# A change to a kernel

A Trainium2 kernel in Tile for eight cores. Each change is traced through the code before it is run; then its result is given, and at the end why.

## The inputs

From the reference program:

~~~python
D_MODEL = 2048
BATCH = 1
SEQ = 512
DEPTH = 1
GRID_W = 64
CTX_LEN = 256
HG_HEADS = 8
HG_DK = 128
HG_DV = 128
HG_WIDTH = HG_HEADS * HG_DV
HG_CHUNK = 32
ATT_HEADS = 8
ATT_KV_HEADS = 2
HEAD_DIM = 128
ATT_WIDTH = ATT_HEADS * HEAD_DIM
WINDOW = 128
ATT_BLOCK = 128
ROPE_THETA = 10000.0
D_MIX = HG_WIDTH + ATT_WIDTH
HG_COLS = 3 * HG_HEADS * HG_DK + 2 * HG_HEADS * HG_DV
ATT_COLS = (ATT_HEADS + 2 * ATT_KV_HEADS) * HEAD_DIM
IN_COLS = HG_COLS + ATT_COLS
D_FF = ((8 * D_MODEL + 3 * 256 - 1) // (3 * 256)) * 256
N_MOD = 6
RMS_EPS = 1e-6
NEG_INF = -1e30
LB_SLACK = 1.0
kernel_name = "hymba_style_hgrn2_window_gqa_dit_block"
_drawn_inputs = setup_float32
def setup_float32(seed: int = 0) -> dict:
    key = jax.random.key(0)
    ks = jax.random.split(key, 17)
    nrm = lambda k, shape, s: s * jax.random.normal(k, shape, jnp.float32)
    hg_lb = nrm(ks[9], (DEPTH + 1, 2, HG_HEADS * HG_DK), 0.1).at[DEPTH].add(LB_SLACK)
    return {
        "x": nrm(ks[0], (BATCH, SEQ, D_MODEL), 1.0),
        "c": nrm(ks[1], (BATCH, D_MODEL), 1.0),
        "ctx": nrm(ks[2], (BATCH, CTX_LEN, D_MODEL), 1.0),
        "c_ctx": nrm(ks[3], (D_MODEL,), 1.0),
        "w_mod": nrm(ks[4], (DEPTH, D_MODEL, N_MOD * D_MODEL), 0.5 * D_MODEL ** -0.5),
        "b_mod": nrm(ks[5], (DEPTH, N_MOD * D_MODEL), 0.01),
        "norm_mix_g": 1.0 + nrm(ks[6], (DEPTH, D_MODEL), 0.05),
        "norm_ffn_g": 1.0 + nrm(ks[7], (DEPTH, D_MODEL), 0.05),
        "w_in": nrm(ks[8], (DEPTH, D_MODEL, IN_COLS), D_MODEL ** -0.5),
        "hg_lb": hg_lb,
        "hg_norm_g": 1.0 + nrm(ks[10], (DEPTH, HG_DV), 0.05),
        "q_norm_g": 1.0 + nrm(ks[11], (DEPTH, HEAD_DIM), 0.05),
        "k_norm_g": 1.0 + nrm(ks[12], (DEPTH, HEAD_DIM), 0.05),
        "attn_sink": nrm(ks[13], (DEPTH, ATT_HEADS), 1.0),
        "w_out": nrm(ks[14], (DEPTH, D_MIX, D_MODEL), D_MIX ** -0.5),
        "w_gate_up": nrm(ks[15], (DEPTH, D_MODEL, 2 * D_FF), D_MODEL ** -0.5),
        "w_down": nrm(ks[16], (DEPTH, D_FF, D_MODEL), D_FF ** -0.5),
    }
def setup_float32(seed=0):
    import zlib
    import numpy as np
    out = dict(_drawn_inputs(seed))
    spreads = {}
    factors = {'ctx': 4.188,
     'b_mod': 5.477,
     'norm_mix_g': 5.85,
     'norm_ffn_g': 3.647,
     'hg_norm_g': 6.611,
     'q_norm_g': 8.0,
     'k_norm_g': 8.0,
     'attn_sink': 8.0}
    for name, (base, spread) in spreads.items():
        noise = np.random.default_rng([zlib.crc32(name.encode()), seed]).standard_normal(out[name].shape)
        drawn = base * np.exp(spread * noise) if base else spread * noise
        out[name] = __import__('jax').numpy.asarray(drawn.astype(out[name].dtype))
    for name, factor in factors.items():
        out[name] = (out[name] * factor).astype(out[name].dtype)
    return out
def setup_inputs():
    return {k: jnp.asarray(v).astype(jnp.bfloat16) for k, v in setup_float32(0).items()}
~~~

## The kernel

This version passes the check below. Parts that the changes do not touch are left out, as marked.

~~~python
import numpy as np
import concourse.bass as bass
from concourse import mybir
BF = mybir.dt.bfloat16
F32 = mybir.dt.float32
U8 = mybir.dt.uint8
ALU = mybir.AluOpType
ACTF = mybir.ActivationFunctionType
AX = mybir.AxisListType.X
ALL = [list(range(8))]
EPS = 1e-6
def input_shard_spec():
    a = ("core_a", "core_b", "hbm")
    return {
        "ctx": (None, a, None),
        "hg_lb": (None, None, a),
        "attn_sink": (None, a),
        "w_out": (None, None, a),
        "w_down": (None, None, a),
    }
def _rope_table():
    p = np.arange(128)
    inv = 10000.0 ** (-np.arange(32, dtype=np.float64) / 32)
    row = np.stack([2 * n + p // 64 for n in range(4)], 1)[:, :, None] * inv
    col = (p % 64)[:, None] * inv
    parts = [np.cos(row), np.sin(row), -np.sin(row)]
    cparts = [np.cos(col), np.sin(col), -np.sin(col)]
    t = np.concatenate([a.reshape(128, 128) for a in parts] + cparts, 1)
    return np.ascontiguousarray(t.astype(np.float32))
def _ropek_table():
    inv = 10000.0 ** (-np.arange(32, dtype=np.float64) / 32)
    out = np.zeros((8, 96, 2, 2, 2, 32))
    out[:, :, 0] = 1.0
    for r in range(8):
        for p in range(64):
            for b, pos in enumerate((r, p)):
                out[r, p, 0, b, :, :] = np.cos(pos * inv)
                out[r, p, 1, b, 0] = -np.sin(pos * inv)
                out[r, p, 1, b, 1] = np.sin(pos * inv)
    return np.ascontiguousarray(out.reshape(768, 256).astype(np.float32))
def _consts():
    i = np.arange(128)
    s, t = i[:, None], i[None, :]
    same = (s // 64) == (t // 64)
    mf = (same & (s <= t)).astype(np.uint8)
    mb = (same & (s >= t)).astype(np.uint8)
    m = np.concatenate([np.tile(mf, (1, 4)), np.tile(mb, (1, 4))], 1)
    ident = (s == t).astype(np.float32)
    left = np.where(t >= s, 0.0, -1e30)
    right = np.where(t <= s, 0.0, -1e30)
    c = np.concatenate([ident, left, right], 1).astype(np.float32)
    return np.ascontiguousarray(m), np.ascontiguousarray(c)
def kernel(tc, ins, outs):
# ... lines 54 to 67 left out
    wd_d = ins["w_down"][0]
    bmod = ins["b_mod"][0]
    from contextlib import ExitStack
    with ExitStack() as st:
        E = st.enter_context
        big = E(tc.tile_pool(name="big", bufs=1))
        sm = E(tc.tile_pool(name="sm", bufs=1))
        K = 1024
        def B(name, shape, dt, off, **kw):
            return big.tile(shape, dt, name=name, offset=int(off), **kw)
        def R2(name, shape, dt, off):
            return big.tile(shape, dt, name=name, tag="r_" + name, bufs=2, offset=int(off))
        def S2(name, shape, dt):
            return sm.tile(shape, dt, name=name, tag="s_" + name, bufs=2)
# ... lines 82 to 90 left out
        HB = 104 * K
# ... lines 92 to 99 left out
        CG = B("CG", [128, 4, 2, 2, 32], F32, HB + 37 * K)
        SG = B("SG", [128, 4, 2, 2, 32], F32, HB + 39 * K)
# ... lines 102 to 104 left out
        x1g_all = [B("x1ga0", [128, 8, 2, 258], BF, 153 * K), B("x1ga1", [128, 8, 2, 256], BF, 162 * K)]
# ... lines 106 to 109 left out
        wC = B("wC", [128, 16, 256], BF, 8 * K)
# ... lines 111 to 113 left out
        EN = mybir.EngineType
# ... lines 115 to 118 left out
        cc_in = sm.tile([128, 2, 16], BF, name="cc_in")
        nc.scalar.dma_start(cc_in[:, 0, :], ins["c"][0].rearrange("(p j) -> p j", p=128))
        nc.scalar.dma_start(cc_in[:, 1, :], ins["c_ctx"].rearrange("(p j) -> p j", p=128))
        identf = sm.tile([128, 128], F32, name="identf")
        nc.scalar.dma_start(identf[:], cst_d[:, 0:128])
        def wmload(chunk):
            t = big.tile([128, 16, 256], BF, name=f"wm{chunk}", tag="wm", bufs=3, offset=80 * K)
            nc.sync.dma_start(t[:], wmod[:, :, bass.ds(pid * 256 + chunk * 2048, 256)])
            return t
        def wload(g):
            o = pid * 128 + col_src[g]
            dst = Wf[:, g] if g < 2 else Wi[:] if g == 2 else Waq[:] if g == 3 else Wqg[:, g - 4]
            nc.sync.dma_start(dst, win[:, :, bass.ds(o, 128)])
        scr = sm.tile([1, 32], BF, name="scr")
        scr32 = sm.tile([1, 32], F32, name="scr32")
        ngate = [0]
        def gate(ap):
            k_ = ngate[0]
            ngate[0] += 1
            dst = scr if ap.dtype == BF else scr32
            nc.sync.dma_start(dst[0:1, k_:k_ + 1], ap)
# ... lines 140 to 142 left out
        rows = sm.tile([32, 128], BF, name="rows")
# ... lines 144 to 150 left out
        ident = sm.tile([128, 128], BF, name="ident")
        nc.vector.tensor_copy(ident[:], identf[:])
        ones_r = sm.tile([128, 1], BF, name="ones_r")
        nc.vector.memset(ones_r[:], 1.0)
        one_row = sm.tile([1, 128], BF, name="one_row")
        nc.vector.memset(one_row[:], 1.0)
        mhalf = sm.tile([128, 1], F32, name="mhalf")
        nc.vector.memset(mhalf[:], -0.5)
        modall = sm.tile([128, 8, 2, 2, 2], F32, name="modall")
        mymod = sm.tile([128, 2, 2, 2], F32, name="mymod")
        shf_all = sm.tile([128, 8, 2], BF, name="shf_all")
        shf_my = sm.tile([128, 2], BF, name="shf_my")
        ssq_all = [sm.tile([128, 8, 2], F32, name=f"ssqa{h}") for h in range(2)]
        ps1 = E(tc.tile_pool(name="ps1", bufs=1, space=bass.MemoryType.PSUM))
        PB = 2048
        def mm(shape=[128, 512], name="mm"):
            return ps1.tile(shape, F32, name=name, tag="mm", bufs=2, offset=2 * PB)
        def tr(shape, name="tr", dt=BF):
            return ps1.tile(shape, dt, name=name, tag="tr", bufs=2, offset=0)
# ... lines 170 to 174 left out
        S = cc1.sems
        nsem = [0]
        def ag(dst, src, pat, cc=None, sems=None, a2a=False):
            if cc is None:
                sem = S[nsem[0]]
                nsem[0] += 1
                cc = cc1
            else:
                sem = sems.pop(0)
            cc.remote_dma_broadcast_einops(dst, src, remote_sem=sem, **{"rearrange" if a2a else "repeat": pat})
            cc.wait_inc(sem, 16, acquire=[dst])
        def POW(ap, p=128, f=1):
            nc.gpsimd.tensor_tensor(ap, ap, mhalf[0:p, :].broadcast_to((p, f)), op=ALU.pow)
        junk = B("junk", [96, 2048], BF, 36 * K)
        ssx = sm.tile([96, 1], F32, name="ssx")
        nc.scalar.activation(junk[:], xs[:], ACTF.Square, accum_out=ssx[:])
        rx = sm.tile([96, 1], F32, name="rx")
        nc.vector.tensor_scalar(rx[:], ssx[:], 1.0 / 2048, EPS, op0=ALU.mult, op1=ALU.add)
        POW(rx[:], 96)
        sct = sm.tile([128, 2, 16], F32, name="sct")
        nc.scalar.activation(sct[:], cc_in[:], ACTF.Tanh, scale=0.5)
        scc = sm.tile([128, 2, 16], BF, name="scc")
# ... lines 197 to 213 left out
        cols = sm.tile([128, 32], F32, name="cols")
# ... lines 215 to 228 left out
        AB = sm.tile([128, 2, 2], F32, name="AB")
        lbt = sm.tile([128, 4], F32, name="lbt")
# ... lines 231 to 234 left out
        hng = sm.tile([128, 1], F32, name="hng")
# ... lines 236 to 238 left out
        rope = sm.tile([128, 480], F32, name="rope")
        nc.sync.dma_start(rope[:], rope_d[:, :])
        kt = sm.tile([96, 2, 2, 2, 32], F32, name="kt")
        nc.sync.dma_start(kt[:].rearrange("p a b w f -> p (a b w f)"), ropek_d[bass.ds(pid * 96, 96), :])
        gb = sm.tile([128, 2, 128], BF, name="gb")
# ... lines 244 to 249 left out
        msk = sm.tile([128, 2, 512], U8, name="msk")
        nc.sync.dma_start(msk[:], msk_d[:, :].rearrange("p (a b) -> p a b", a=2))
        mbf = sm.tile([128, 2, 128], F32, name="mbf")
        nc.sync.dma_start(mbf[:], cst_d[:, 128:384].rearrange("p (a b) -> p a b", a=2))
        sink = sm.tile([128, 1], BF, name="sink")
        nc.sync.dma_start(sink[:], ins["attn_sink"][0:1, 0:1].broadcast_to((128, 1)))
        wload(4)
        GUC = pid * 704
        def guload(dst, col, n):
            nc.sync.dma_start(dst, wgu_d[:, :, bass.ds(GUC + col, n)])
        nc.gpsimd.memset(scm[:], 0.0)
# ... lines 261 to 269 left out
        gbf = sm.tile([128, 128], F32, name="gbf")
# ... lines 271 to 284 left out
        def modul(dst, src, j, lc, on_act):
            R, h = j // 2, j % 2
            o_ = dst[:, j, :].rearrange("p (r t) -> p r t", r=8)
            if on_act:
                nc.scalar.activation(o_, src[:, :, j, :], ACTF.Identity, scale=modall[:, R, h, 0, lc:lc + 1], bias=modall[:, R, h, 1, lc:lc + 1])
            else:
                nc.vector.tensor_scalar(o_, src[:, :, j, :], modall[:, R, h, 0, lc:lc + 1], modall[:, R, h, 1, lc:lc + 1], op0=ALU.mult, op1=ALU.add)
        with tc.manual_schedule(engines={EN.Activation}):
# ... lines 293 to 297 left out
            for d in range(2):
# ... lines 299 to 303 left out
                for j in range(16):
                    nc.tensor.matmul(fl[:], Wf[:, d, j, :], hTl[:, j, :], start=(j == 0), stop=(j == 15))
                nc.scalar.activation(tt[:, d, 256:768] if d == 0 else tt[:, d, 0:512], fl[:], ACTF.Tanh, scale=0.5)
            for d in range(2):
                nc.scalar.activation(lf[:, d, :], tt[:, d, :], ACTF.Ln, scale=AB[:, 0, d:d + 1], bias=AB[:, 1, d:d + 1])
            for d in range(2):
                nc.vector.tensor_tensor_scan(pc[:, d, 1:769], lf[:, d, :], lf[:, d, :], 0.0, op0=ALU.add, op1=ALU.bypass)
        def rope_mul(src, cg, sg_, n, p):
            ra = R2("ra", [128, 2, 2, 2, 32], F32, 68 * K)
            rb = R2("rb", [128, 2, 2, 2, 32], F32, 70 * K)
            pv = src.rearrange("p q (b w f) -> p q b w f", b=2, w=2)
            nc.vector.tensor_tensor(ra[0:p], pv, cg, op=ALU.mult)
            for w in range(2):
                nc.vector.tensor_tensor(rb[0:p, :, :, w, :], pv[:, :, :, 1 - w, :], sg_[:, :, :, w, :], op=ALU.mult)
            return ra, rb
        pkv = mm([96, 4, 128], name="pkv")
        for j in range(16):
            nc.tensor.matmul(pkv[:].rearrange("p a b -> p (a b)"), hown[:, j, :], Wkv[j // 8][:, j % 8, :], start=(j == 0), stop=(j == 15))
        ssk = sm.tile([96, 2], F32, name="ssk")
# ... lines 323 to 327 left out
        for d in range(2):
            nc.gpsimd.tensor_scalar(tt[:, d, :], tt[:, d, :], -1.0, AB[:, 0, d:d + 1], op0=ALU.add, op1=ALU.mult)
        nsink = sm.tile([128, 2], F32, name="nsink")
        nc.gpsimd.tensor_scalar(nsink[:, 0:1], sink[:], -1.0, None, op0=ALU.mult)
        nc.gpsimd.tensor_copy(nsink[:, 1:2], sink[:])
        mbias = sm.tile([128, 2, 128], BF, name="mbias")
        nc.gpsimd.tensor_copy(mbias[:], mbf[:])
        kvb = B("kvb", [96, 4, 128], BF, HB + 32 * K)
        nc.scalar.copy(kvb[:, 2:4, :], pkv[:, 2:4, :])
        rak, rbk = rope_mul(pkv[:, 0:2, :], kt[:, None, 0].broadcast_to((96, 2, 2, 2, 32)), kt[:, None, 1].broadcast_to((96, 2, 2, 2, 32)), 2, 96)
        qrk = R2("qr", [128, 2, 128], F32, 72 * K)
# ... lines 339 to 342 left out
        for q in range(4):
            nc.tensor.transpose(pkt[:, q, :], kvb[:, q, :], ident[0:96, 0:96])
        kvs = B("kvs", [128, 8, 2, 96], BF, 75 * K)
        pkt_v = pkt[:].rearrange("p (w h) t -> p h w t", h=2)
# ... lines 347 to 349 left out
        wload(5)
        gate(kvs[0:1, 0, 0, 0:1])
        wm_gm = wmload(2)
        wm_sf = wmload(4)
        xown = sm.tile([128, 4, 256], BF, name="xown")
        nc.sync.dma_start(xown[:], x[:, bass.ds(pid * 256, 256)].rearrange("(n p) c -> p n c", p=128))
        brow = sm.tile([1, 256], BF, name="brow")
        nc.sync.dma_start(brow[:], bmod[bass.ds(pid * 256 + 5 * 2048, 256)][None, :])
        lnh = sm.tile([128, 1], F32, name="lnh")
        nc.gpsimd.memset(lnh[:], float(np.log(0.5)))
        vi = B("vi", [128, 6, 128], BF, 56 * K)
        vv = B("vv", [128, 6, 128], BF, 57.5 * K)
        pic = mm([128, 2, 128], name="pic")
        for i in range(2):
            for j in range(16):
                nc.tensor.matmul(pic[:, i, :], hTc[:, j, i * 128:(i + 1) * 128], Wi[:, j, :], start=(j == 0), stop=(j == 15))
        nc.scalar.copy(vi[:, 0:2, :], pic[:])
        pil = mm([128, 4, 128], name="pil")
        for i in range(4):
            for j in range(16):
                nc.tensor.matmul(pil[:, i, :], hTl[:, j, i * 128:(i + 1) * 128], Wi[:, j, :], start=(j == 0), stop=(j == 15))
        nc.scalar.copy(vi[:, 2:6, :], pil[:])
        for d in range(2):
            M = pc[:, d, 32:32 + 768].rearrange("p (c t) -> p c t", t=64)[:, :, 0:1]
            src = pc[:, d, 1:769] if d == 0 else pc[:, d, 0:768]
            nc.vector.tensor_tensor(lf[:, d, :].rearrange("p (c t) -> p c t", t=64), src.rearrange("p (c t) -> p c t", t=64),
                                    M.broadcast_to((128, 12, 64)), op=ALU.subtract)
            sgn = 1.0 if d == 0 else -1.0
            nc.scalar.activation(ek[:, d, :], lf[:, d, :], ACTF.Exp, scale=-sgn)
            nc.vector.scalar_tensor_tensor(kinv[:, d, :], tt[:, d, :], -1.0, ek[:, d, :], op0=ALU.mult, op1=ALU.mult)
        dd = sm.tile([128, 2, 11], F32, name="dd")
# ... lines 381 to 384 left out
        def pb(b, shape, name, dt=F32):
            return ps1.tile(shape, dt, name=name, tag=f"k{b}", bufs=1, offset=b * PB)
        def pb2(b, shape, name):
            return ps1.tile(shape, F32, name=name, tag=f"kk{b}", bufs=1, offset=b * PB)
        wo = B("wo", [128, 16, 256], BF, 48 * K)
        nc.sync.dma_start(wo[:], wo_d)
        rqk = sm.tile([128, 4], F32, name="rqk")
        nrq = sm.tile([128, 4], F32, name="nrq")
        qTs = B("qTs", [128, 4, 128], BF, 59 * K)
        pls = {}
        def aq_mm(i2, i, bank, js=range(16)):
            if i == 0 and js[0] == 0:
                pls[i2] = pb(bank, [128, 2, 128], "pl")
            for j in js:
                nc.tensor.matmul(pls[i2][:, i, :], hTl[:, j, (2 * i2 + i) * 128:(2 * i2 + i + 1) * 128], Waq[:, j, :], start=(j == 0), stop=(j == 15))
        def aq_stat(i2):
            for i in range(2):
                sqj = S2("sqj", [128, 128], BF)
                nc.scalar.activation(sqj[:], pls[i2][:, i, :], ACTF.Square, accum_out=rqk[:, 2 * i2 + i:2 * i2 + i + 1])
        def aq_rstd(i2):
            sl = slice(2 * i2, 2 * i2 + 2)
            nc.gpsimd.tensor_scalar(rqk[:, sl], rqk[:, sl], 128 * EPS, None, op0=ALU.add)
            POW(rqk[:, sl], 128, 2)
            nc.gpsimd.tensor_scalar(nrq[:, sl], rqk[:, sl], -1.0, None, op0=ALU.mult)
        qkbs = {}
        def aq_rope(i2):
            sl = slice(2 * i2, 2 * i2 + 2)
            ra, rb = rope_mul(pls[i2][:], CG[:, sl], SG[:, sl], 2, 128)
            qkb = R2("qkb", [128, 2, 128], BF, 74.5 * K)
            nc.vector.tensor_tensor(qkb[:].rearrange("p q d -> p (q d)"), ra[:].rearrange("p q b w f -> p (q b w f)"), rb[:].rearrange("p q b w f -> p (q b w f)"), op=ALU.add)
            qkbs[i2] = qkb
        def aq_T(i2):
            sl = slice(2 * i2, 2 * i2 + 2)
            pk = pb(0, [128, 2, 128], "pk2", BF)
            for i in range(2):
                nc.tensor.transpose(pk[:, i, :], qkbs[i2][:, i, :], ident[:])
            nc.vector.tensor_copy(qTs[:, sl, :], pk[:])
        def v_tiles():
            vTc = B("vTc", [128, 768], BF, 60 * K)
            nc.gpsimd.tensor_copy(vTc[:, 0:256].rearrange("p (r t) -> p r t", r=8), kv_all[:, :, 1, 64:96])
            nc.gpsimd.tensor_copy(vTc[:, 256:768].rearrange("p (r t) -> p r t", r=8), kv_all[:, :, 1, 0:64])
            return vTc
        def v_T(vTc):
            pk = pb(0, [128, 6, 128], "pkv6", BF)
            for b in range(6):
                nc.tensor.transpose(pk[:, b, :], vTc[:, b * 128:(b + 1) * 128], ident[:])
            return pk
        vblk = [[0, 1, 2, 3, 4, 5], [2, 3, 4, 5, 0, 1]]
        Wst = [[B(f"Ws{d}{b}", [128, 128], F32, 62 * K + (2 * d + b) * 512) for b in range(2)] for d in range(2)]
        Rb = [B(f"Rb{d}", [128, 8, 128], BF, (64 + 2 * d) * K) for d in range(2)]
        order = [list(range(12)), list(range(11, -1, -1))]
        def kin_T(d):
            pk = pb(d, [128, 6, 128], "pkT", BF)
            for b in range(6):
                nc.tensor.transpose(pk[:, b, :], kinv[:, d, b * 128:(b + 1) * 128], ident[:])
            nc.vector.tensor_copy(kiT[:, d, :, :], pk[:])
        pus = {}
        def u_mm(grp, bank):
            pu2 = pus[grp] = [pb(bank + h_, [128, 2, 2, 128], "pu") for h_ in range(2)]
            for d in range(2):
                for u in range(4):
                    c = order[d][grp * 4 + u]
                    blk, half = c // 2, c % 2
                    nc.tensor.matmul(pu2[half][:, d, u // 2, :], kiT[half * 64:half * 64 + 64, d, blk, :], vi[half * 64:half * 64 + 64, vblk[d][blk], :], start=True, stop=True)
        def u_steps(grp, us=range(4)):
            for u in us:
                for d in range(2):
                    u_step(grp, d, u, pus[grp])
        def u_step(grp, d, u, pu2):
# ... lines 454 to 457 left out
            if sidx == 0:
                nc.vector.tensor_copy(cur[:], pu_u)
                return
            dc = dd[:, d, c - 1:c] if d == 0 else dd[:, d, c:c + 1]
            if sidx >= 4:
                lc = c - 4 if d == 0 else c
                if d == 0 or grp == 2:
                    nc.scalar.activation(Rb[d][:, lc, :], prev[:], ACTF.Copy, scale=dc)
                else:
                    nc.gpsimd.tensor_scalar(Rb[d][:, lc, :], prev[:], dc, None, op0=ALU.mult)
            if sidx < 11:
                nc.vector.scalar_tensor_tensor(cur[:], prev[:], dc, pu_u, op0=ALU.mult, op1=ALU.add)
        def q_mm(hf, bank):
            ts = slice(hf * 256, hf * 256 + 256)
            pq = pb(bank, [128, 256], "pq")
            for j in range(16):
                nc.tensor.matmul(pq[:], Wqg[:, 0, j, :], hTl[:, j, ts], start=(j == 0), stop=(j == 15))
            return pq
        def q_tanh(hf, pq):
            ts = slice(hf * 256, hf * 256 + 256)
            nc.scalar.activation(qsb[:, ts], pq[:], ACTF.Tanh, scale=0.5)
        def q_post(hf, pq):
            ts = slice(hf * 256, hf * 256 + 256)
            nc.vector.scalar_tensor_tensor(qsb[:, ts], qsb[:, ts], 1.0, pq[:], op0=ALU.add, op1=ALU.mult)
            nc.gpsimd.tensor_tensor(qdec[:, 1, ts], qsb[:, ts], eq[:, 1, ts], op=ALU.mult)
            nc.vector.tensor_tensor(qdec[:, 0, ts], qsb[:, ts], eq[:, 0, ts], op=ALU.mult)
        thg = B("thg", [128, 512], F32, HB + 6 * K)
        sg = sm.tile([128, 512], BF, name="sg")
        def g_mm(hf, bank):
            ts = slice(hf * 256, hf * 256 + 256)
            pgt = pb(bank, [128, 256], "pgt")
            for j in range(16):
                nc.tensor.matmul(pgt[:], Wqg[:, 1, j, :], hTl[:, j, ts], start=(j == 0), stop=(j == 15))
            return pgt
        def g_tanh(hf, pgt):
            ts = slice(hf * 256, hf * 256 + 256)
            nc.scalar.activation(thg[:, ts], pgt[:], ACTF.Tanh, scale=0.5)
        def g_post(hf, pgt):
            ts = slice(hf * 256, hf * 256 + 256)
            nc.vector.scalar_tensor_tensor(sg[:, ts], thg[:, ts], 1.0, pgt[:], op0=ALU.add, op1=ALU.mult)
        def intra(hf, bank):
            ts = slice(hf * 256, hf * 256 + 256)
            psc = pb(bank, [128, 2, 256], "psc")
            for d in range(2):
                for i in range(2):
                    o = qoff[d] + (2 * hf + i) * 128
                    nc.tensor.matmul(psc[:, d, i * 128:(i + 1) * 128], kinv[:, d, o:o + 128], qdec[:, d, (2 * hf + i) * 128:(2 * hf + i + 1) * 128], start=True, stop=True)
            nc.vector.copy_predicated(scm[:, :, ts], msk[:, :, ts], psc[:])
        def out_T(hf, bank):
            poT = pb(bank, [128, 256], "poT")
            for i in range(2):
                for d in range(2):
                    nc.tensor.matmul(poT[:, i * 128:(i + 1) * 128], vi[:, 2 + 2 * hf + i, :], scm[:, d, (2 * hf + i) * 128:(2 * hf + i + 1) * 128], start=(d == 0 and i == 0), stop=False, skip_group_check=True)
            for u in range(4):
                for d in range(2):
                    lc = 4 * hf + u
                    nc.tensor.matmul(poT[:, u * 64:(u + 1) * 64], Rb[d][:, lc, :], qdec[:, d, lc * 64:(lc + 1) * 64], start=False, stop=True, skip_group_check=True)
            return poT
        o1 = B("o1", [128, 512], F32, HB + 2 * K)
        ohT = [sm.tile([128, 256], BF, name=f"ohT{h}") for h in range(2)]
        oaT = [sm.tile([128, 256], BF, name=f"oaT{h}") for h in range(2)]
        rTs = [sm.tile([128, 2], F32, name=f"rT{h}") for h in range(2)]
        def ro_sq(hf, poT):
            osq = B(f"osq{hf}", [128, 256], BF, HB + 4 * K + hf * 512)
            nc.scalar.activation(osq[:], poT[:], ACTF.Square)
            return osq
        def ro_ss(hf, osq, bank):
            pss = pb(bank, [128, 2], "pss")
            for i in range(2):
                nc.tensor.matmul(pss[:, i:i + 1], osq[:, i * 128:(i + 1) * 128], ones_r[:], start=True, stop=True)
            nc.vector.tensor_scalar(rTs[hf][:], pss[:], 1.0 / 128, EPS, op0=ALU.mult, op1=ALU.add)
            POW(rTs[hf][:], 128, 2)
        def ro_o1(hf, poT):
            ts = slice(hf * 256, hf * 256 + 256)
            nc.vector.scalar_tensor_tensor(o1[:, ts], poT[:], hng[:], sg[:, ts], op0=ALU.mult, op1=ALU.mult)
        def spread(dst, src, i):
            nc.tensor.matmul(dst, src[:, i:i + 1].broadcast_to((128, 128)), identf[:], start=True, stop=True)
        def ro_half(hf, bank):
            rso = pb(bank, [128, 256], "rso")
            for i in range(2):
                spread(rso[:, i * 128:(i + 1) * 128], rTs[hf], i)
            ts = slice(hf * 256, hf * 256 + 256)
            nc.vector.tensor_tensor(ohT[hf][:], o1[:, ts], rso[:], op=ALU.mult)
        Pn = {}
        def attn_front(n, bank):
            kb = [b for b in (n - 1, n, n + 1) if 0 <= b < 4]
            nb = len(kb)
            ps_ = pb2(bank, [128, 1024], "ps_")
            nc.tensor.matmul(ps_[:, 256:512].rearrange("p (r t) -> p r t", r=8), qTs[:, n, :], kv_all[:, :, 0, 64:96], start=True, stop=True)
            nc.tensor.matmul(ps_[:, 512:512 + nb * 128].rearrange("p (r t) -> p r t", t=64), qTs[:, n, :], kv_all[:, 2 * kb[0]:2 * kb[-1] + 2, 0, 0:64], start=True, stop=False, skip_group_check=True)
            if n > 0:
                nc.tensor.matmul(ps_[:, 512:640], ident[:], mbias[:, 0, :], start=False, stop=(n == 3), skip_group_check=True)
            if n < 3:
                nc.tensor.matmul(ps_[:, 512 + (nb - 1) * 128:512 + nb * 128], ident[:], mbias[:, 1, :], start=False, stop=True, skip_group_check=True)
            nt = 2 + nb
            sc = ps_[:, 256:256 + nt * 128]
            mx = sm.tile([128, 2], F32, name=f"mx{n}")
            nc.vector.reduce_max(mx[:, 0:1], sc, axis=AX)
            nc.vector.tensor_scalar(mx[:, 1:2], mx[:, 0:1], nrq[:, n:n + 1], nsink[:, 0:1], op0=ALU.mult, op1=ALU.min)
            P = big.tile([128, 640], BF, name="P", tag="r_P", bufs=4, offset=75 * K)
            sme = sm.tile([128, 4], F32, name=f"sme{n}")
            nc.scalar.activation(P[:, 0:nt * 128], sc, ACTF.Exp, scale=rqk[:, n:n + 1], bias=mx[:, 1:2], accum_out=sme[:, 0:1])
            nc.scalar.activation(sme[:, 1:2], nsink[:, 1:2], ACTF.Exp, bias=mx[:, 1:2])
            Pn[n] = (P, sme)
        def attn_norm(n):
            P, sme = Pn[n]
            nt = 2 + len([b for b in (n - 1, n, n + 1) if 0 <= b < 4])
            nc.vector.tensor_tensor(sme[:, 2:3], sme[:, 0:1], sme[:, 1:2], op=ALU.add)
            nc.vector.reciprocal(sme[:, 3:4], sme[:, 2:3])
            nc.vector.tensor_scalar(P[:, 0:nt * 128], P[:, 0:nt * 128], sme[:, 3:4], None, op0=ALU.mult)
            Pn[n] = P
        def attn_back(n):
            kb = [b for b in (n - 1, n, n + 1) if 0 <= b < 4]
            nt = 2 + len(kb)
            P = Pn[n]
            pp = pb(2 if n == 1 else 0, [128, 5, 128], "pp", BF)
            for b in range(nt):
                nc.tensor.transpose(pp[:, b, :], P[:, b * 128:(b + 1) * 128], ident[:])
            PT = R2("PT", [128, 5, 128], BF, 72 * K)
            if n != 2:
                nc.vector.tensor_copy(PT[:, 0:nt, :], pp[:, 0:nt, :])
            else:
                nc.scalar.copy(PT[:, 0:nt, :], pp[:, 0:nt, :])
            Pn[n] = PT
        def attn_pv(n):
            kb = [b for b in (n - 1, n, n + 1) if 0 <= b < 4]
            nt = 2 + len(kb)
            PT = Pn[n]
            po = pb(7 if n < 2 else 1, [128, 128], "po")
            for b in range(nt):
                vb = b if b < 2 else 2 + kb[b - 2]
                nc.tensor.matmul(po[:], vv[:, vb, :], PT[:, b, :], start=(b == 0), stop=(b == nt - 1))
            dst = oaT[n // 2][:, (n % 2) * 128:(n % 2) * 128 + 128]
            if n % 2:
                nc.scalar.copy(dst, po[:])
            else:
                nc.vector.tensor_copy(dst, po[:])
        x1b = sm.tile([128, 2, 2, 256], BF, name="x1b")
        rsb = []
        def out_part(hf, px1, part):
            src = (mg_h, mg_a)[part][hf]
            for h in range(2):
                for k_ in range(8):
                    nc.tensor.matmul(px1[:, h, :], wo[:, part * 8 + k_, h * 128:(h + 1) * 128], src[:, k_, :],
                                     start=(part == 0 and h == 0 and k_ == 0), stop=(part == 1 and k_ == 7), skip_group_check=True)
        def x1_post(hf, px1):
            ts = slice(hf * 256, hf * 256 + 256)
            x1T = R2("x1T", [128, 2, 256], F32, HB + 8 * K)
            x1s = R2("x1s", [128, 2, 256], BF, HB + 12 * K)
            x1q = R2("x1q", [128, 2, 256], BF, HB + 14 * K)
            for h in range(2):
                nc.vector.scalar_tensor_tensor(x1T[:, h, :], px1[:, h, :], gtm[:, h:h + 1], xTo[:, h, ts], op0=ALU.mult, op1=ALU.add)
                nc.scalar.activation(x1s[:, h, :], x1T[:, h, :], ACTF.Copy, scale=Gf[:, h:h + 1])
            ag(x1g_all[hf][:, :, :, 0:256], x1s[:], "R p h t -> S p R h t")
            nc.scalar.activation(x1q[:], x1T[:], ACTF.Square)
            return x1T, x1q
        def x1_ssq(hf, x1T, x1q):
            pq_ = pb(0, [128, 2], "pq_")
            for i in range(2):
                for h in range(2):
                    nc.tensor.matmul(pq_[:, i:i + 1], x1q[:, h, i * 128:(i + 1) * 128], ones_r[:], start=(h == 0), stop=(h == 1))
            ssq_s = R2("ssq_s", [128, 2], F32, HB + 16 * K)
            nc.vector.tensor_copy(ssq_s[:], pq_[:])
            ssq_[hf] = ssq_s
            ag(ssq_all[hf][:], ssq_s[:], "R p t -> S p R t")
        r1s = {}
        ssq_ = {}
        def rstd_a(hf):
            r1 = sm.tile([128, 2], F32, name=f"r1{hf}")
            nc.gpsimd.tensor_tensor(ssq_all[hf][:, 0:4], ssq_all[hf][:, 0:4], ssq_all[hf][:, 4:8], op=ALU.add)
            nc.gpsimd.tensor_tensor(ssq_all[hf][:, 0:2], ssq_all[hf][:, 0:2], ssq_all[hf][:, 2:4], op=ALU.add)
            nc.gpsimd.tensor_tensor(r1[:], ssq_all[hf][:, 0], ssq_all[hf][:, 1], op=ALU.add)
            nc.gpsimd.tensor_scalar(r1[:], r1[:], 1.0 / 2048, EPS, op0=ALU.mult, op1=ALU.add)
            POW(r1[:], 128, 2)
            r1s[hf] = r1
        def x1_bf(hf, x1T):
            nc.gpsimd.tensor_copy(x1b[:, hf], x1T[:])
        def rstd(hf):
            r1 = r1s[hf]
            pr = pb(1, [128, 256], "pr")
            for i in range(2):
                spread(pr[:, i * 128:(i + 1) * 128], r1, i)
            r_ = B(f"rsb{hf}", [128, 256], F32, (74 + hf) * K)
            nc.scalar.copy(r_[:], pr[:])
            rsb.append(r_)
        x1tok = B("x1tok", [128, 4, 256], BF, 72 * K)
        def x1_tok(n):
            px = pb(n % 2, [128, 2, 128], "px2", BF)
            for h in range(2):
                nc.tensor.transpose(px[:, h, :], x1b[:, n // 2, h, (n % 2) * 128:(n % 2) * 128 + 128], ident[:])
            nc.vector.tensor_copy(x1tok[:, n, :], px[:].rearrange("p a b -> p (a b)"))
        act_all = [B(f"act{h}", [128, 8, 6, 256], BF, (104 + 24 * h) * K) for h in range(2)]
        y_all = [B(f"y{n}", [128, 8, 256], BF, (56 + 4 * n) * K) for n in range(4)]
        act_my = [B(f"actm{h}", [128, 6, 256], BF, (170 + 3 * h) * K) for h in range(2)]
        bias = sm.tile([128, 11], F32, name="bias")
        ffb = [5, 4, 2, 3]
        ffn_ = [0]
        def fft(shape, name):
            n_ = ffn_[0]
            ffn_[0] += 1
            return pb(ffb[n_] if n_ < 4 else (7, 5, 4, 2, 3, 6)[(n_ - 4) % 6], shape, name)
        def wcol(kt, t):
            if t == 5:
                return wM[:, kt, :]
            if t in (4, 10):
                return wE[:, kt, t // 10, 0:128]
            w_, o_ = ((wA, wC)[t // 2], (t % 2) * 128) if t < 4 else ((wB, wD)[(t - 6) // 2], (t % 2) * 128)
            return w_[:, kt, o_:o_ + 128]
        def gate_mm(hf, tt_):
            xa = x1g_all[hf]
            n = 257 if hf == 0 else 256
            dst = fft([128, n], f"pg{tt_ % 2}")
            for kt in range(16):
                nc.tensor.matmul(dst[:], wcol(kt, tt_), xa[:, kt // 2, kt % 2, 0:n], start=(kt == 0), stop=(kt == 15))
            if hf == 0:
                nc.vector.tensor_copy(bias[:, tt_:tt_ + 1], dst[:, 256:257])
            return dst[:, 0:256]
        def gate_up(hf, t, mid=None, pre=None):
            if pre:
                pg, pu_ = pre
            else:
                pg = gate_mm(hf, t)
                pu_ = gate_mm(hf, t + 6) if t < 5 else None
            if mid:
                mid()
            gu_b(hf, t, *gu_a(hf, t, pg, pu_))
        def gu_a(hf, t, pg, pu_):
            g1 = R2("g1", [128, 256], F32, 176 * K)
            gs = R2("gs", [128, 256], BF, 180 * K)
            nc.vector.tensor_tensor(g1[:], pg, rsb[hf][:], op=ALU.mult)
            if t < 5:
                u1 = R2("u1", [128, 256], F32, 178 * K)
                nc.scalar.activation(gs[:], g1[:], ACTF.Silu, bias=bias[:, t:t + 1])
                nc.vector.tensor_tensor(u1[:], pu_, rsb[hf][:], op=ALU.mult)
                return gs, u1
            u2 = R2("u2", [64, 256], BF, 181 * K)
            nc.scalar.activation(gs[0:64, :], g1[0:64, :], ACTF.Silu, bias=bias[0:64, 5:6])
            nc.scalar.activation(u2[:], g1[64:128, :], ACTF.Identity, bias=bias[64:128, 5:6])
            return gs, u2
        def gu_b(hf, t, gs, u1):
            if t < 5:
                nc.vector.scalar_tensor_tensor(act_my[hf][:, t, :], u1[:], bias[:, t + 6:t + 7], gs[:], op0=ALU.add, op1=ALU.mult)
            else:
                nc.vector.tensor_tensor(act_my[hf][0:64, 5, :], gs[0:64, :], u1[:], op=ALU.mult)
        def down(n, cc, T, wd):
            hf, o = n // 2, (n % 2) * 128
            py = fft([128, 256], "py")
            first = True
            for t in range(6):
                for r in range(8):
                    kp = 128 if t < 5 else 64
                    nc.tensor.matmul(py[:], act_all[hf][0:kp, r, t, o:o + 128], wd[0:kp, r, t, :], start=first, stop=(t == 5 and r == 7))
                    first = False
            y1 = R2("y1", [128, 256], F32, 182 * K)
            nc.vector.tensor_tensor(y1[:], py[:], gtf[:], op=ALU.mult)
            yb = R2("yb", [128, 256], BF, 184 * K)
            nc.vector.tensor_tensor(yb[:], y1[:], x1tok[:, n, :], op=ALU.add)
            ag(y_all[n][:], yb[:], "R p c -> S p R c", cc, T)
            nc.sync.dma_start(out[0, n * 128:(n + 1) * 128, :].rearrange("p (r c) -> p r c", r=8), y_all[n][:])
        kin_T(0)
        kin_T(1)
        for d in range(2):
            nc.scalar.activation(eq[:, d, :], lf[:, d, qoff[d]:qoff[d] + 512], ACTF.Exp, scale=(1.0, -1.0)[d], bias=lnh[:])
        vTc = v_tiles()
        aq_mm(0, 0, 2)
        u_mm(0, 6)
        u_mm(1, 4)
        aq_mm(0, 1, 2)
        u_steps(0)
        aq_stat(0)
        pq0 = q_mm(0, 3)
        u_steps(1, (0, 1))
        q_tanh(0, pq0)
        u_steps(1, (2, 3))
        u_mm(2, 6)
        q_post(0, pq0)
        pgt0 = g_mm(0, 1)
        u_steps(2)
        intra(0, 5)
        aq_rstd(0)
        pkv6 = v_T(vTc)
        aq_mm(1, 0, 3)
        poT0 = out_T(0, 4)
        osq = ro_sq(0, poT0)
        g_tanh(0, pgt0)
        nc.scalar.copy(vv[:], pkv6[:])
        aq_rope(0)
        aq_mm(1, 1, 3, range(8))
        ro_ss(0, osq, 2)
        g_post(0, pgt0)
        aq_T(0)
        ro_o1(0, poT0)
        aq_mm(1, 1, 3, range(8, 16))
        aq_stat(1)
        ro_half(0, 2)
        ag(mg_h[0][:], ohT[0][:], "R p t -> S p R t")
        gate(ohT[0][0:1, 0:1])
        wm_hf = wmload(3)
        attn_front(0, 6)
        attn_front(1, 4)
        pxo = [pb(2 * h, [128, 4, 128], "px", BF) for h in range(2)]
        for h in range(2):
            for n in range(4):
                nc.tensor.transpose(pxo[h][:, n, :], xown[:, n, h * 128:(h + 1) * 128], ident[:])
        pq1 = q_mm(1, 1)
        attn_norm(0)
        xTo = sm.tile([128, 2, 512], BF, name="xTo")
        for h in range(2):
            nc.vector.tensor_copy(xTo[:, h, :], pxo[h][:].rearrange("p a b -> p (a b)"))
        attn_norm(1)
        q_tanh(1, pq1)
        px = pb(6, [128, 2, 256], "px10")
        pm2 = pb(5, [128, 3, 2], "pm2")
        def mod2(kind):
            wmt = (wm_gm, wm_sf, wm_hf)[kind]
            for h in range(2):
                for j in range(16):
                    nc.tensor.matmul(pm2[:, kind, h:h + 1], wmt[:, j, h * 128:(h + 1) * 128], scc[:, 0, j:j + 1], start=(j == 0), stop=(j == 15))
        attn_back(0)
        mod2(0)
        attn_back(1)
        attn_pv(0)
        mod2(1)
        attn_pv(1)
        ag(mg_a[0][:], oaT[0][:], "R p t -> S p R t")
        gate(oaT[0][0:1, 128:129])
        guload(wA[:], 0, 256)
        q_post(1, pq1)
        aq_rstd(1)
        aq_rope(1)
        out_part(0, px, 0)
        mod2(2)
        gtm = sm.tile([128, 2], F32, name="gtm")
        Gf = sm.tile([128, 2], F32, name="Gf")
        nc.vector.tensor_tensor(gtm[:], pm2[:, 0, :], bcol(2), op=ALU.add)
        nc.vector.tensor_tensor(Gf[:], pm2[:, 1, :], bcol(4), op=ALU.add)
        nc.vector.scalar_tensor_tensor(Gf[:], Gf[:], 1.0, cols[:, 14:16], op0=ALU.add, op1=ALU.mult)
        nc.vector.tensor_tensor(shf_my[:], pm2[:, 2, :], bcol(3), op=ALU.add)
        ag(shf_all[:], shf_my[:], "R p f -> S p R f")
        out_part(0, px, 1)
        x1a, x1q0 = x1_post(0, px)
        intra(1, 4)
        aq_T(1)
        pgt1 = g_mm(1, 7)
        g_tanh(1, pgt1)
        poT1 = out_T(1, 1)
        osq = ro_sq(1, poT1)
        x1_ssq(0, x1a, x1q0)
        gate(ssq_[0][0:1, 0:1])
        guload(wB[:], 5632, 256)
        attn_front(2, 2)
        g_post(1, pgt1)
        ro_ss(1, osq, 4)
        ro_o1(1, poT1)
        attn_front(3, 6)
        ro_half(1, 4)
        ag(mg_h[1][:], ohT[1][:], "R p t -> S p R t")
        gate(ohT[1][0:1, 0:1])
        guload(wC[:], 256, 256)
        nc.vector.tensor_copy(x1g_all[0][:, :, :, 256], shf_all[:])
        x1_bf(0, x1a)
        attn_norm(2)
        pg00 = gate_mm(0, 0)
        attn_back(2)
        attn_norm(3)
        pg01 = gate_mm(0, 1)
        attn_pv(2)
        attn_back(3)
        attn_pv(3)
        ag(mg_a[1][:], oaT[1][:], "R p t -> S p R t")
        gate(oaT[1][0:1, 128:129])
        guload(wD[:], 5632 + 256, 256)
        guload(wE[:, :, 0, :], 512, 192)
        guload(wE[:, :, 1, :], 5632 + 512, 192)
        rstd_a(0)
        pu00 = gate_mm(0, 6)
        pu01 = gate_mm(0, 7)
        rstd(0)
        px = pb(6, [128, 2, 256], "px11")
        out_part(1, px, 0)
        out_part(1, px, 1)
        for hf in range(2):
            nc.gpsimd.memset(act_my[hf][64:128, 5, :], 0.0)
        x1b_, x1q1 = x1_post(1, px)
        ga = gu_a(0, 0, pg00, pu00)
        gb_ = gu_a(0, 1, pg01, pu01)
        pg02 = gate_mm(0, 2)
        x1_ssq(1, x1b_, x1q1)
        gate(ssq_[1][0:1, 0:1])
        wm_gf = wmload(5)
        for w in range(2):
            nc.gpsimd.tensor_copy(wM[:, :, w * 64:w * 64 + 64], wE[:, :, w, 128:192])
        rstd_a(1)
        x1_bf(1, x1b_)
        gu_b(0, 0, *ga)
        gu_b(0, 1, *gb_)
        pu02 = gate_mm(0, 8)
        gate_up(0, 2, None, (pg02, pu02))
        cm1.__exit__(None, None, None)
        gtf = sm.tile([128, 256], F32, name="gtf")
        def gate_ffn():
            pgf = pb(1, [128, 256], "pgf")
            for j in range(16):
                nc.tensor.matmul(pgf[:], scc[:, 0, j:j + 1].broadcast_to((128, 128)), wm_gf[:, j, :], start=(j == 0), stop=False)
            nc.tensor.matmul(pgf[:], one_row[:], brow[:], start=False, stop=True)
            nc.scalar.copy(gtf[:], pgf[:])
        sh2 = [act_all[0][:], act_all[1][:]] + [y_all[n][:] for n in range(4)]
        with tc.collective(replica_groups=ALL, shared_outs=sh2, sems=8) as cc2:
            T = list(cc2.sems)
            for hf in range(2):
                for t in range(6):
                    if hf == 0 and t > 2:
                        gate_up(hf, t)
                    elif hf == 1:
                        gate_up(hf, t, (lambda: rstd(1)) if t == 0 else None)
                    if hf == 0 and t in (3, 4) or hf == 1 and t in (1, 2):
                        x1_tok(2 * hf + t - (3, 1)[hf])
                    if hf == 0 and t == 4:
                        gate_ffn()
                        wd = B("wd", [128, 8, 6, 256], BF, 80 * K)
                        for r in range(8):
                            nc.sync.dma_start(wd[:, r, 0:5, :], wd_d[704 * r:704 * r + 640, :].rearrange("(t p) c -> p t c", p=128))
                        nc.sync.dma_start(wd[0:64, :, 5, :], wd_d.rearrange("(r f) c -> f r c", f=704)[640:704])
                    if t in (2, 5):
                        p = t // 3
                        ag(act_all[hf][:, :, 3 * p:3 * p + 3, :], act_my[hf][:, 3 * p:3 * p + 3, :], "R p t c -> S p R t c", cc2, T)
            for n in range(4):
                down(n, cc2, T, wd)
~~~

## The check

Each version is built for the chip and then run in the instruction-level simulator with its race detector on. The run must end, and the outputs must be finite and agree with the reference within bounds. A version can fail by a data race, a semaphore race, a deadlock, NaN or inf, wrong values, a read of memory that it has not written, or a refusal by the build. The simulator fills memory that was never written with NaN and refuses most reads of bytes that still belong to an earlier tile. Tile gives a tile its slot at its first write; tiles of one tag take their slots in the order in which the code first writes them, while other ready work may be reordered; a deadlock over slots is found when the kernel is built. The race detector takes semaphore waits and drains, with what follows from them, as order. Queue order serves between TensorE's matmuls and transposes, except in the row-tile case below; on another engine it does not order a compute instruction's write after an earlier compute instruction's read, whatever the distance. It also counts as data races, when nothing orders them, two engines on one PSUM bank and 32-partition quadrant, reads included; two matmuls from different row tiles of one tiling mode into one bank and quadrant; and two Pool instructions in which different Q7 cores both read or both write the same 16 partitions, the cores being counted from each operand's start partition. A wait on an engine's compute instruction covers its earlier compute instructions. Most reads of SBUF or PSUM bytes last written under another tensor's name are refused, padding included.

## Change 1, to the kernel above

~~~diff
--- before.py
+++ after.py
@@ -413,9 +413,9 @@
             qkb = R2("qkb", [128, 2, 128], BF, 74.5 * K)
             nc.vector.tensor_tensor(qkb[:].rearrange("p q d -> p (q d)"), ra[:].rearrange("p q b w f -> p (q b w f)"), rb[:].rearrange("p q b w f -> p (q b w f)"), op=ALU.add)
             qkbs[i2] = qkb
-        def aq_T(i2):
+        def aq_T(i2, bank):
             sl = slice(2 * i2, 2 * i2 + 2)
-            pk = pb(0, [128, 2, 128], "pk2", BF)
+            pk = pb(bank, [128, 2, 128], "pk2", BF)
             for i in range(2):
                 nc.tensor.transpose(pk[:, i, :], qkbs[i2][:, i, :], ident[:])
             nc.vector.tensor_copy(qTs[:, sl, :], pk[:])
@@ -650,12 +650,12 @@
         y_all = [B(f"y{n}", [128, 8, 256], BF, (56 + 4 * n) * K) for n in range(4)]
         act_my = [B(f"actm{h}", [128, 6, 256], BF, (170 + 3 * h) * K) for h in range(2)]
         bias = sm.tile([128, 11], F32, name="bias")
-        ffb = [5, 4, 2, 3]
+        ffb = [6, 7, 5, 4]
         ffn_ = [0]
         def fft(shape, name):
             n_ = ffn_[0]
             ffn_[0] += 1
-            return pb(ffb[n_] if n_ < 4 else (7, 5, 4, 2, 3, 6)[(n_ - 4) % 6], shape, name)
+            return pb(ffb[n_] if n_ < 4 else (3, 6, 5, 7, 4, 2)[(n_ - 4) % 6], shape, name)
         def wcol(kt, t):
             if t == 5:
                 return wM[:, kt, :]
@@ -699,14 +699,17 @@
                 nc.vector.scalar_tensor_tensor(act_my[hf][:, t, :], u1[:], bias[:, t + 6:t + 7], gs[:], op0=ALU.add, op1=ALU.mult)
             else:
                 nc.vector.tensor_tensor(act_my[hf][0:64, 5, :], gs[0:64, :], u1[:], op=ALU.mult)
+                nc.scalar.copy(act_my[hf][64:128, 5, :], act_my[hf][0:64, 5, :])
+        def pack(hf):
+            v = act_all[hf][64:128, :, 5, :].rearrange("p (a b) c -> p a b c", b=2)
+            nc.vector.tensor_copy(v[:, :, 0, :], v[:, :, 1, :])
         def down(n, cc, T, wd):
             hf, o = n // 2, (n % 2) * 128
             py = fft([128, 256], "py")
             first = True
             for t in range(6):
-                for r in range(8):
-                    kp = 128 if t < 5 else 64
-                    nc.tensor.matmul(py[:], act_all[hf][0:kp, r, t, o:o + 128], wd[0:kp, r, t, :], start=first, stop=(t == 5 and r == 7))
+                for r in (range(8) if t < 5 else range(0, 8, 2)):
+                    nc.tensor.matmul(py[:], act_all[hf][:, r, t, o:o + 128], wd[:, r, t, :], start=first, stop=(t == 5 and r == 6))
                     first = False
             y1 = R2("y1", [128, 256], F32, 182 * K)
             nc.vector.tensor_tensor(y1[:], py[:], gtf[:], op=ALU.mult)
@@ -744,48 +747,45 @@
         aq_rope(0)
         aq_mm(1, 1, 3, range(8))
         ro_ss(0, osq, 2)
+        aq_T(0, 5)
         g_post(0, pgt0)
-        aq_T(0)
-        ro_o1(0, poT0)
         aq_mm(1, 1, 3, range(8, 16))
         aq_stat(1)
+        ro_o1(0, poT0)
+        attn_front(0, 6)
         ro_half(0, 2)
         ag(mg_h[0][:], ohT[0][:], "R p t -> S p R t")
         gate(ohT[0][0:1, 0:1])
         wm_hf = wmload(3)
-        attn_front(0, 6)
         attn_front(1, 4)
-        pxo = [pb(2 * h, [128, 4, 128], "px", BF) for h in range(2)]
+        pxo = pb(2, [128, 2, 4, 128], "px", BF)
         for h in range(2):
             for n in range(4):
-                nc.tensor.transpose(pxo[h][:, n, :], xown[:, n, h * 128:(h + 1) * 128], ident[:])
-        pq1 = q_mm(1, 1)
-        attn_norm(0)
-        xTo = sm.tile([128, 2, 512], BF, name="xTo")
-        for h in range(2):
-            nc.vector.tensor_copy(xTo[:, h, :], pxo[h][:].rearrange("p a b -> p (a b)"))
-        attn_norm(1)
-        q_tanh(1, pq1)
+                nc.tensor.transpose(pxo[:, h, n, :], xown[:, n, h * 128:(h + 1) * 128], ident[:])
         px = pb(6, [128, 2, 256], "px10")
-        pm2 = pb(5, [128, 3, 2], "pm2")
+        pm2 = pb(1, [128, 3, 2], "pm2")
         def mod2(kind):
             wmt = (wm_gm, wm_sf, wm_hf)[kind]
             for h in range(2):
                 for j in range(16):
                     nc.tensor.matmul(pm2[:, kind, h:h + 1], wmt[:, j, h * 128:(h + 1) * 128], scc[:, 0, j:j + 1], start=(j == 0), stop=(j == 15))
+        mod2(0)
+        mod2(1)
+        attn_norm(0)
         attn_back(0)
-        mod2(0)
+        attn_norm(1)
+        xTo = sm.tile([128, 2, 512], BF, name="xTo")
+        nc.vector.tensor_copy(xTo[:].rearrange("p h t -> p (h t)"), pxo[:].rearrange("p h a b -> p (h a b)"))
         attn_back(1)
         attn_pv(0)
-        mod2(1)
         attn_pv(1)
         ag(mg_a[0][:], oaT[0][:], "R p t -> S p R t")
         gate(oaT[0][0:1, 128:129])
         guload(wA[:], 0, 256)
-        q_post(1, pq1)
         aq_rstd(1)
         aq_rope(1)
         out_part(0, px, 0)
+        aq_T(1, 0)
         mod2(2)
         gtm = sm.tile([128, 2], F32, name="gtm")
         Gf = sm.tile([128, 2], F32, name="Gf")
@@ -796,48 +796,47 @@
         ag(shf_all[:], shf_my[:], "R p f -> S p R f")
         out_part(0, px, 1)
         x1a, x1q0 = x1_post(0, px)
-        intra(1, 4)
-        aq_T(1)
-        pgt1 = g_mm(1, 7)
-        g_tanh(1, pgt1)
-        poT1 = out_T(1, 1)
-        osq = ro_sq(1, poT1)
+        pq1 = q_mm(1, 3)
         x1_ssq(0, x1a, x1q0)
         gate(ssq_[0][0:1, 0:1])
         guload(wB[:], 5632, 256)
+        guload(wC[:], 256, 256)
+        q_tanh(1, pq1)
+        q_post(1, pq1)
+        pgt1 = g_mm(1, 7)
+        g_tanh(1, pgt1)
         attn_front(2, 2)
+        intra(1, 4)
+        nc.vector.tensor_copy(x1g_all[0][:, :, :, 256], shf_all[:])
         g_post(1, pgt1)
+        pg00 = gate_mm(0, 0)
+        poT1 = out_T(1, 5)
+        osq = ro_sq(1, poT1)
+        attn_norm(2)
+        attn_front(3, 2)
+        pg01 = gate_mm(0, 1)
         ro_ss(1, osq, 4)
         ro_o1(1, poT1)
-        attn_front(3, 6)
+        attn_back(2)
+        attn_norm(3)
+        pu00 = gate_mm(0, 6)
         ro_half(1, 4)
         ag(mg_h[1][:], ohT[1][:], "R p t -> S p R t")
-        gate(ohT[1][0:1, 0:1])
-        guload(wC[:], 256, 256)
-        nc.vector.tensor_copy(x1g_all[0][:, :, :, 256], shf_all[:])
-        x1_bf(0, x1a)
-        attn_norm(2)
-        pg00 = gate_mm(0, 0)
-        attn_back(2)
-        attn_norm(3)
-        pg01 = gate_mm(0, 1)
         attn_pv(2)
         attn_back(3)
+        x1_bf(0, x1a)
+        rstd_a(0)
+        pu01 = gate_mm(0, 7)
         attn_pv(3)
         ag(mg_a[1][:], oaT[1][:], "R p t -> S p R t")
         gate(oaT[1][0:1, 128:129])
         guload(wD[:], 5632 + 256, 256)
         guload(wE[:, :, 0, :], 512, 192)
         guload(wE[:, :, 1, :], 5632 + 512, 192)
-        rstd_a(0)
-        pu00 = gate_mm(0, 6)
-        pu01 = gate_mm(0, 7)
         rstd(0)
-        px = pb(6, [128, 2, 256], "px11")
+        px = pb(2, [128, 2, 256], "px11")
         out_part(1, px, 0)
         out_part(1, px, 1)
-        for hf in range(2):
-            nc.gpsimd.memset(act_my[hf][64:128, 5, :], 0.0)
         x1b_, x1q1 = x1_post(1, px)
         ga = gu_a(0, 0, pg00, pu00)
         gb_ = gu_a(0, 1, pg01, pu01)
@@ -856,7 +855,7 @@
         cm1.__exit__(None, None, None)
         gtf = sm.tile([128, 256], F32, name="gtf")
         def gate_ffn():
-            pgf = pb(1, [128, 256], "pgf")
+            pgf = pb(0, [128, 256], "pgf")
             for j in range(16):
                 nc.tensor.matmul(pgf[:], scc[:, 0, j:j + 1].broadcast_to((128, 128)), wm_gf[:, j, :], start=(j == 0), stop=False)
             nc.tensor.matmul(pgf[:], one_row[:], brow[:], start=False, stop=True)
@@ -872,14 +871,19 @@
                         gate_up(hf, t, (lambda: rstd(1)) if t == 0 else None)
                     if hf == 0 and t in (3, 4) or hf == 1 and t in (1, 2):
                         x1_tok(2 * hf + t - (3, 1)[hf])
-                    if hf == 0 and t == 4:
+                    if hf == 1 and t == 0:
                         gate_ffn()
                         wd = B("wd", [128, 8, 6, 256], BF, 80 * K)
                         for r in range(8):
                             nc.sync.dma_start(wd[:, r, 0:5, :], wd_d[704 * r:704 * r + 640, :].rearrange("(t p) c -> p t c", p=128))
-                        nc.sync.dma_start(wd[0:64, :, 5, :], wd_d.rearrange("(r f) c -> f r c", f=704)[640:704])
+                        for h in range(2):
+                            wv = wd[h * 64:h * 64 + 64, :, 5, :].rearrange("p (a b) c -> p a b c", b=2)
+                            nc.sync.dma_start(wv[:, :, 0, :], wd_d.rearrange("(r h f) c -> h f r c", h=2, f=704)[h, 640:704])
                     if t in (2, 5):
                         p = t // 3
                         ag(act_all[hf][:, :, 3 * p:3 * p + 3, :], act_my[hf][:, 3 * p:3 * p + 3, :], "R p t c -> S p R t c", cc2, T)
+            pack(0)
             for n in range(4):
                 down(n, cc2, T, wd)
+                if n == 0:
+                    pack(1)
~~~

### Trace

1. Hunks in order.
 - `aq_T` takes `bank`.
 - `ffb` becomes [6,7,5,4] and the cycle (3,6,5,7,4,2).
 - `gu_b` adds an Activation copy of `act_my` partitions 0:64 to 64:128 at t=5. New `pack(hf)` copies odd-r slots of `act_all[hf][64:128, :, 5]` into even ones. `down` uses r=0,2,4,6 at t=5 with 128 partitions.
 - Attention and gating calls are reordered. `pxo` becomes one tile in bank 2, and `pm2` moves to bank 1.
 - Second-half work is reordered: `q_mm(1,3)`, `out_T(1,5)`, `attn_front(2,2)`, `attn_front(3,2)`, `px11` in bank 2. The `wC` load moves earlier, one gate goes, and the Pool memset of `act_my` goes.
 - `pgf` moves to bank 0. `gate_ffn` and the `wd` load move to hf=1, t=0, the last `wd` block becomes two DMAs, and `pack` calls are added.

2. PSUM, first stretch, in code order. `kin_T` uses banks 0 and 1, `pls[0]` bank 2, `u_mm` 6,7 then 4,5 then 6,7, `pq0` bank 3, `pgt0` bank 1, `intra(0,5)` bank 5, `pkv6` bank 0, `pls[1]` bank 3 and `poT0` bank 4. Does `aq_T(0, 5)` meet a live tile? Group 1 in banks 4,5 ended with `u_steps(1, (2, 3))`, and `psc` ended with `copy_predicated`. `pss` in bank 2 follows `aq_rope(0)`, the last reader of `pls[0]`. All free.

3. `attn_front(0, 6)` takes banks 6,7 after `u_steps(2)`. The body of `u_step` is partly left out, but it receives `pus[grp]` and the printed calls end there. The moved call needs `qTs[:,0]` from `aq_T(0, 5)` and `rqk`/`nrq` column 0 from `aq_rstd(0)`, both earlier. `attn_front(1, 4)` takes 4,5: `poT0` was last read by `ro_o1(0, poT0)` and `pk2` by the `qTs` copy, both above it.

4. `pxo` is [128,2,4,128] bf16: 2*4*128*2 = 2048 bytes, one bank exactly. It follows `rso` in bank 2, which the `ohT[0]` product has read. The eight transposes are non-accumulating with even 128-element runs. The new `xTo` copy flattens h, a, b in the same order on both sides (1024 elements) and precedes `attn_back(1)`, which puts `pp` in bank 2.

5. `pm2` in bank 1: does anything else want bank 1 before its last reader, `shf_my`? `attn_back(0)` uses 0, `attn_back(1)` 2, `attn_pv` of 0 and 1 uses 7, `px10` 6 and `aq_T(1, 0)` 0. None. Its six groups run one after another, so a `first_mm` clear touches bits of finished groups only; the Trainium skill's PSUM page says such a clear leaves data. Sound.

6. Second half. `q_mm(1, 3)` follows `aq_rope(1)`, the last reader of `pls[1]`. `pq_` in bank 0 follows `aq_T(1, 0)`. `pgt1` in 7 follows `attn_pv(1)`. `attn_front(2, 2)` in 2,3 comes after `q_post(1, pq1)`. `psc` in 4 follows `ps_` of n=1. `pg00` goes to 6 after `x1_post(0, px)`, `poT1` to 5, `pg01` to 7 after `g_post(1, pgt1)`, `pss` and `rso` to 4. `pu00` goes to 5 after `ro_o1(1, poT1)`; `pu01` goes to 4 after `ro_half(1, 4)`. `px11` in 2 follows n=3's Exp. `po` and `pr` share bank 1 in order. No tile is asked for while an earlier occupant still has a reader further down the code.

7. The cycle: call 4 (`pg02`) gets 3, call 5 gets 6, then 5,7 for t=3, 4,2 for t=4, and 3 for t=5. hf=1 starts with 6,5, then 7,4, then 2,3. Each pair is read by its `gu_a` before its bank returns. `gu_a(0,0)` and `gu_a(0,1)` free 6,5 and 7,4 before call 5. Banks 0 and 1 serve `x1_tok`, `pgf` and `pr` only. The change agrees with itself.

8. Does the earlier `guload(wC[:], 256, 256)` destroy live input? `wC` covers 8K to 16K; neighbours' offsets are in left-out lines. `g_mm(1, 7)`, later in code, still reads `Wqg` and `hTl`. A tile's slot follows the release of its overlapping predecessor, and that release depends on every accessor; so an overlap delays the DMA. No cycle is visible, since `g_mm(1, 7)` needs nothing from `wC`, and first readers of `wC` are in `gate_mm(0, 2)`. Which tiles lie there is left out. The `wB` load raises the same question with the same reach.

9. SBUF reuse at printed offsets. The second `qkb` slot is 75K to 75.5K, inside P slot 0; P0 is last read in `attn_back(0)`, before `aq_rope(1)`. `rsb0` at 74K overlaps the second `PT` slot (73.25K to 74.5K), last read by `attn_pv(3)`, before `rstd(0)`. `wd` (80K to 104K, 24576 bytes) is written after `gate_ffn` has read `wm_gf`. Clean.

10. Removed memset: who writes `act_my[hf][64:128, 5]` now? `nc.scalar.copy(act_my[hf][64:128, 5, :], act_my[hf][0:64, 5, :])`, after the Vector product of the same rows and before the t=5 `ag`. Both operands are SBUF, 64 partitions, starting at 64 and 0; the kept `u2` line moves partitions 64:128 to 0:64 on the same engine. Written under its own name, and no NaN remains.

11. `pack`: slice [64,8,256] splits to a=4, b=2, so slot 2a receives rank 2a+1's rows in partitions 64:128. Could it run before the remote data lands? `cc.wait_inc(sem, 16, acquire=[dst])` covers `act_all[hf][:, :, 3:6, :]`, and the pack is a tracked read and write of that tile after both calls. Source and destination slots are disjoint bytes, so the VectorE overlap hazard does not arise. Each peer writes these bytes once, so no later arrival overwrites the result. `pack(1)` precedes `down(2)`.

12. Weights: `"(r h f) c -> h f r c"` with h=2, f=704 on 5632 rows gives r=4; element [h,f,r] is row 1408r + 704h + f. For h=1, r=3, f=640: row 5568 = 7*704+640, rank 7. It lands in `wd[64:128, 6, 5]`, matching step 11. Destination `wv[:, :, 0, :]` is [64,4,256], equal to the source. Even slots are written on all 128 partitions; unwritten odd slots are never read. The group starts at t=0,r=0 and stops at t=5,r=6. The product sums all 8*64 tail features once.

13. Semaphores: first-collective `ag` calls keep count and order; the second makes four plus four for `sems=8`. Dropping one `gate` leaves fewer `scr` columns used. On Pool, moved `x1_bf(0, x1a)` and `rstd_a(0)` start at partition 0 on different tiles, and removing the memset removes a partition-64 start.

14. Moved `x1g_all[0][:, :, :, 256]` copy still follows the `shf_all` `ag` and precedes `gate_mm(0, 0)`, which reads 257 columns; the remote data covers 0:256 only.

15. No fault follows from the printed lines. The riskiest new access is `pack` rewriting `act_all` that peers fill, closed by the acquire in `ag` and the one-write-per-peer count. The residue is the hidden offsets around `wB` and `wC`. The forecast is a pass.

Verdict before the run: it passes the check (chance of passing: 82 in 100).

### Result

The version passed the check.

## Why change 1 passed

A near version deadlocked:

~~~text
concourse.bass_interp.DeadlockException: Deadlock detected!
Tile pp_1033 (needed by I-1034, InstMatmult from kernel.py::575) is waiting for a slot of tag 'k0' of pool 'ps1' (bufs=1); all of that tag's slots are held by px_954.
If the tiles on a line above must be live at the same time, raise bufs= for their tag or give some of them another tag.
If tiles on the same bytes must be live at the same time, give one of them other bytes, for example with offset= or a larger ring window.
Core 0, ins I-1035, InstMatmult from kernel.py::575 deadlocked waiting for instruction I-1034, InstMatmult from kernel.py::575 to start in instruction I-1035
[cut]
~~~

From that version to this one:

~~~diff
--- before.py
+++ after.py
@@ -759,8 +759,8 @@
         wm_hf = wmload(3)
         attn_front(1, 4)
-        pxo = [pb(2 * h, [128, 4, 128], "px", BF) for h in range(2)]
+        pxo = pb(2, [128, 2, 4, 128], "px", BF)
         for h in range(2):
             for n in range(4):
-                nc.tensor.transpose(pxo[h][:, n, :], xown[:, n, h * 128:(h + 1) * 128], ident[:])
+                nc.tensor.transpose(pxo[:, h, n, :], xown[:, n, h * 128:(h + 1) * 128], ident[:])
         px = pb(6, [128, 2, 256], "px10")
         pm2 = pb(1, [128, 3, 2], "pm2")
@@ -776,6 +776,5 @@
         attn_norm(1)
         xTo = sm.tile([128, 2, 512], BF, name="xTo")
-        for h in range(2):
-            nc.vector.tensor_copy(xTo[:, h, :], pxo[h][:].rearrange("p a b -> p (a b)"))
+        nc.vector.tensor_copy(xTo[:].rearrange("p h t -> p (h t)"), pxo[:].rearrange("p h a b -> p (h a b)"))
         attn_back(1)
         attn_pv(0)
~~~

The easiest place to break was the tile order on bank 0 once the `xTo` copy moved behind `attn_back(0)`. In code order `attn_norm(0)` and `attn_back(0)` now come first, and `attn_back(0)` asks `pb(2 if n == 1 else 0, ...)` for `pp`, tag `k0`, which has `bufs=1`.

In the near version `pxo` was two tiles, `pb(2 * h, ...)`, so one `px` sat in `k0`. Its reader, the `nc.vector.tensor_copy(xTo[:, h, :], ...)` loop, stands after `attn_back(0)`. The message reports the wait: `pp_1033` waits for a slot of `k0`, held by `px_954`. Tiles of one tag are first written in code order; the holder's last reader stands later in the code than the request. The Vector `PT` copy of `attn_back(0)`, which needs `pp`, stands before that reader on the same engine; the cut message does not print that part of the cycle.

The passing line `pxo = pb(2, [128, 2, 4, 128], "px", BF)` puts all eight transposes in bank 2: 2*4*128*2 = 2048 bytes, one bank. Bank 0 is then free for `pp` of n=0. Bank 2 is asked for next by `attn_back(1)`, and the single `xTo` copy stands before it. The starting kernel also used banks 0 and 2, but was protected because its `xTo` loop stood before `attn_back(0)`.

The trace in hindsight. The forecast was right. Step 4 decided it: the 2048-byte count and "precedes `attn_back(1)`, which puts `pp` in bank 2" are the two facts that matter; step 5 adds that `attn_back(0)` uses bank 0. The trace did not say that a `px` half in bank 0 would have blocked `attn_back(0)`.

Step 7 is false in "Banks 0 and 1 serve `x1_tok`, `pgf` and `pr` only": `x1_ssq(1, x1b_, x1q1)`, between calls 4 and 5, also puts `pq_` in bank 0. Its copy to `ssq_s` reads that tile before the next request for bank 0, so the forecast is not touched. 

Step 3 rested on the partly omitted `u_step`, step 8 on left-out offsets near `wB` and `wC`. The pass settles both for the simulator, as it does the `pack` ordering in step 11. Chip behaviour: not run.

To carry over. When a PSUM tile's last reader is moved past other code, check each bank the tile holds against every request for that bank, under the same tag or another, now standing before that reader; with `bufs=1`, such a request can deadlock the build.
